# A change to a kernel

A Trainium2 kernel in Tile for eight cores. Each change is traced through the code before it is run; then its result is given, and at the end why.

## The reference

~~~python
import math
import jax, jax.numpy as jnp
from jax import lax
import numpy as np
D_MODEL = 2048
BATCH = 1
SEQ = 256
DEPTH = 1
N_MEM = 256
CONV_WIDTH = D_MODEL // 2
CONV_K = 3
HG_HEADS = 8
HG_KEY_DIM = 128
HG_VAL_DIM = D_MODEL // 2 // HG_HEADS
HG_FWIDTH = HG_HEADS * HG_KEY_DIM
HG_VWIDTH = HG_HEADS * HG_VAL_DIM
HG_CHUNK = 64
LOG_TINY = 1e-30
MEM_HEADS = 4
MEM_HEAD_DIM = D_MODEL // 2 // MEM_HEADS
MEM_WIDTH = MEM_HEADS * MEM_HEAD_DIM
BRANCH_WIDTH = D_MODEL // 2
N_BRANCH = 3
FFN_DIM = 256 * (-(-8 * D_MODEL // (3 * 256)))
RMS_EPS = 1e-6
IN_SPLITS = [CONV_WIDTH, CONV_WIDTH, CONV_WIDTH,
             HG_FWIDTH, HG_FWIDTH, HG_VWIDTH, HG_VWIDTH,
             MEM_WIDTH,
             D_MODEL, D_MODEL, D_MODEL]
N_IN = sum(IN_SPLITS)
kernel_name = 'hybrid_conv_hgrn2_memxattn_block'
def rms_norm(x, w):
    xf = x.astype(jnp.float32)
    y = xf * lax.rsqrt(jnp.mean(xf * xf, axis=-1, keepdims=True) + RMS_EPS)
    return (y * w.astype(jnp.float32)).astype(x.dtype)
def causal_dwconv3(u, w):
    s = u.shape[1]
    up = jnp.pad(u, ((0, 0), (CONV_K - 1, 0), (0, 0)))
    return up[:, :s] * w[0] + up[:, 1:s + 1] * w[1] + up[:, 2:] * w[2]
def hgrn2_chunked(q, k, v, log_f):
    bsz, s, h, dk = q.shape
    dv = v.shape[-1]
    n = s // HG_CHUNK
    def chunks(a):
        a = a.astype(jnp.float32).reshape(bsz, n, HG_CHUNK, h, a.shape[-1])
        return jnp.moveaxis(a, 1, 0)
    qc, kc, vc = chunks(q), chunks(k), chunks(v)
    bc = jnp.cumsum(chunks(log_f), axis=2)
    mask = jnp.tril(jnp.ones((HG_CHUNK, HG_CHUNK), dtype=bool))[None, :, :, None, None]
    def step(state, inp):
        qi, ki, vi, bi = inp
        o_inter = jnp.einsum('bchk,bhkv->bchv', qi * jnp.exp(bi), state)
        diff = bi[:, :, None] - bi[:, None, :]
        decay = jnp.where(mask, jnp.exp(jnp.minimum(diff, 0.0)), 0.0)
        scores = jnp.einsum('bihk,bijhk,bjhk->bhij', qi, decay, ki)
        o_intra = jnp.einsum('bhij,bjhv->bihv', scores, vi)
        b_last = bi[:, -1]
        k_to_end = ki * jnp.exp(b_last[:, None] - bi)
        state = jnp.exp(b_last)[..., None] * state + jnp.einsum('bjhk,bjhv->bhkv', k_to_end, vi)
        return state, o_inter + o_intra
    s0 = jnp.zeros((bsz, h, dk, dv), jnp.float32)
    _, o = lax.scan(step, s0, (qc, kc, vc, bc))
    return jnp.moveaxis(o, 0, 1).reshape(bsz, s, h, dv)
def setup_float32(seed: int = 0) -> dict:
    key = jax.random.key(0)
    ks = jax.random.split(key, 20)
    def nrm(k, shape, scale):
        return jax.random.normal(k, shape, jnp.float32) * scale
    def gain(k):
        return 1.0 + nrm(k, (DEPTH, D_MODEL), 0.02)
    return {
        'x': nrm(ks[0], (BATCH, SEQ, D_MODEL), 1.0),
        'mem': nrm(ks[1], (BATCH, N_MEM, D_MODEL), 1.0),
        'w_in': nrm(ks[2], (DEPTH, D_MODEL, N_IN), D_MODEL ** -0.5),
        'conv_mix_w': nrm(ks[3], (DEPTH, CONV_K, CONV_WIDTH), CONV_K ** -0.5),
        'hg_lower_bounds': nrm(ks[4], (DEPTH, HG_FWIDTH), 0.1),
        'hg_norm_w': 1.0 + nrm(ks[5], (DEPTH, HG_VWIDTH), 0.02),
        'w_mem_kv': nrm(ks[6], (DEPTH, D_MODEL, 2 * MEM_WIDTH), D_MODEL ** -0.5),
        'w_branch': nrm(ks[7], (DEPTH, N_BRANCH, BRANCH_WIDTH, D_MODEL), BRANCH_WIDTH ** -0.5),
        'w_out': nrm(ks[8], (DEPTH, D_MODEL, D_MODEL), D_MODEL ** -0.5),
        'norm_mix_pre': gain(ks[9]),
        'norm_mix_post': gain(ks[10]),
        'norm_mem': gain(ks[11]),
        'norm_ffn_pre': gain(ks[12]),
        'norm_ffn_post': gain(ks[13]),
        'w_ffn_up': nrm(ks[14], (DEPTH, D_MODEL, 2 * FFN_DIM), D_MODEL ** -0.5),
        'conv_ffn_w': nrm(ks[15], (DEPTH, CONV_K, FFN_DIM), CONV_K ** -0.5),
        'conv_ffn_b': nrm(ks[16], (DEPTH, FFN_DIM), 0.01),
        'w_ffn_down': nrm(ks[17], (DEPTH, FFN_DIM, D_MODEL), FFN_DIM ** -0.5),
    }
def reference_float32(x, mem, w_in, conv_mix_w, hg_lower_bounds, hg_norm_w, w_mem_kv, w_branch, w_out,
              norm_mix_pre, norm_mix_post, norm_mem, norm_ffn_pre, norm_ffn_post,
              w_ffn_up, conv_ffn_w, conv_ffn_b, w_ffn_down):
    bsz, s, _ = x.shape
    dt = x.dtype
    lb_soft = jax.nn.softmax(hg_lower_bounds.astype(jnp.float32), axis=0)
    lb_all = jnp.cumsum(lb_soft, axis=0) - lb_soft[0]
    split_idx = list(np.cumsum(IN_SPLITS)[:-1])
    for l in range(DEPTH):
        h = rms_norm(x, norm_mix_pre[l])
        proj = jnp.einsum('bsd,dn->bsn', h, w_in[l])
        (cb, cc, cv, hq, hf, hi, hg, mq, ga, gb, gm) = jnp.split(proj, split_idx, axis=-1)
        y_a = cb * causal_dwconv3(cc * cv, conv_mix_w[l])
        q = jax.nn.silu(hq).reshape(bsz, s, HG_HEADS, HG_KEY_DIM) * (HG_KEY_DIM ** -0.5)
        lb = jnp.clip(lb_all[l], 0.0, 1.0).reshape(HG_HEADS, HG_KEY_DIM)
        zf = hf.astype(jnp.float32).reshape(bsz, s, HG_HEADS, HG_KEY_DIM)
        log_f = jnp.logaddexp(jnp.log(lb + LOG_TINY), jnp.log1p(-lb) + jax.nn.log_sigmoid(zf))
        k = -jnp.expm1(log_f)
        vin = hi.reshape(bsz, s, HG_HEADS, HG_VAL_DIM)
        o = hgrn2_chunked(q, k, vin, log_f)
        o = o * lax.rsqrt(jnp.mean(o * o, axis=-1, keepdims=True) + RMS_EPS)
        o = o * hg_norm_w[l].astype(jnp.float32).reshape(HG_HEADS, HG_VAL_DIM)
        y_b = (o.reshape(bsz, s, HG_VWIDTH) * jax.nn.silu(hg.astype(jnp.float32))).astype(dt)
        mh = rms_norm(mem, norm_mem[l])
        mk, mv = jnp.split(jnp.einsum('bmd,dn->bmn', mh, w_mem_kv[l]), 2, axis=-1)
        qh = mq.reshape(bsz, s, MEM_HEADS, MEM_HEAD_DIM)
        kh = mk.reshape(bsz, N_MEM, MEM_HEADS, MEM_HEAD_DIM)
        vh = mv.reshape(bsz, N_MEM, MEM_HEADS, MEM_HEAD_DIM)
        sc = jnp.einsum('bshd,bmhd->bhsm', qh, kh).astype(jnp.float32) * (MEM_HEAD_DIM ** -0.5)
        p = jax.nn.softmax(sc, axis=-1).astype(dt)
        y_m = jnp.einsum('bhsm,bmhd->bshd', p, vh).reshape(bsz, s, MEM_WIDTH)
        merged = (jax.nn.sigmoid(ga) * jnp.einsum('bsc,cd->bsd', y_a, w_branch[l, 0])
                  + jax.nn.sigmoid(gb) * jnp.einsum('bsc,cd->bsd', y_b, w_branch[l, 1])
                  + jax.nn.sigmoid(gm) * jnp.einsum('bsc,cd->bsd', y_m, w_branch[l, 2]))
        mix_out = jnp.einsum('bsd,de->bse', merged, w_out[l])
        x = x + rms_norm(mix_out, norm_mix_post[l])
        h2 = rms_norm(x, norm_ffn_pre[l])
        up_g, up_v = jnp.split(jnp.einsum('bsd,df->bsf', h2, w_ffn_up[l]), 2, axis=-1)
        act = jax.nn.gelu(causal_dwconv3(up_g, conv_ffn_w[l]) + conv_ffn_b[l], approximate=True) * up_v
        ffn_out = jnp.einsum('bsf,fd->bsd', act, w_ffn_down[l])
        x = x + rms_norm(ffn_out, norm_ffn_post[l])
    return x
_drawn_inputs = setup_float32
def setup_float32(seed=0):
    import zlib
    import numpy as np
    out = dict(_drawn_inputs(seed))
    spreads = {}
    factors = {'hg_norm_w': 27.154,
     'norm_mix_post': 3.478,
     'norm_mem': 8.0,
     'norm_ffn_pre': 3.504,
     'norm_ffn_post': 16.631,
     'conv_ffn_b': 24.296}
    for name, (base, spread) in spreads.items():
        noise = np.random.default_rng([zlib.crc32(name.encode()), seed]).standard_normal(out[name].shape)
        drawn = base * np.exp(spread * noise) if base else spread * noise
        out[name] = __import__('jax').numpy.asarray(drawn.astype(out[name].dtype))
    for name, factor in factors.items():
        out[name] = (out[name] * factor).astype(out[name].dtype)
    return out
def setup_inputs():
    return {k: jnp.asarray(v).astype(jnp.bfloat16) for k, v in setup_float32(0).items()}
def reference(**inputs):
    out = reference_float32(**{k: v.astype(jnp.float32) for k, v in inputs.items()})
    return jax.tree.map(lambda v: v.astype(jnp.bfloat16), out)
~~~

## The kernel

This version passes the check below. Parts that the changes do not touch are left out, as marked.

~~~python
import numpy as np
import concourse.bass as bass
from concourse import mybir
from concourse.libnrt import CoreAddress, get_dma_mask_from_physical
F32 = mybir.dt.float32
BF = mybir.dt.bfloat16
I8 = mybir.dt.int8
ACTF = mybir.ActivationFunctionType
ALU = mybir.AluOpType
AX = mybir.AxisListType
ALL = ("core_a", "core_b", "hbm")
GROUPS = [list(range(8))]
EPS = 1e-6
TINY = 1e-30
LN2 = 0.6931471805599453
def input_shard_spec():
    return {
        "mem": (None, ALL, None),
        "conv_mix_w": (None, None, ALL),
        "hg_lower_bounds": (None, ALL),
        "hg_norm_w": (None, ALL),
        "w_branch": (None, None, None, ALL),
        "w_out": (None, ALL, None),
        "conv_ffn_w": (None, None, ALL),
        "conv_ffn_b": (None, ALL),
        "w_ffn_down": (None, ALL, None),
    }
def kernel(tc, ins, outs):
    nc = tc.nc
    V, S, PE, GP, SP = nc.vector, nc.scalar, nc.tensor, nc.gpsimd, nc.sync
# ... lines 31 to 41 left out
    with contextlib.ExitStack() as st:
# ... lines 43 to 50 left out
        def ps(shape, dt=F32):
            if ring[0] is not None:
                ring[0] = 1 - ring[0]
            return pp.tile(shape, dt, name="ps", tag="pd" if ring[0] else "ps")
        def big(shape, dt, nm):
            return tp.tile(shape, dt, name=nm, tag="rr", bufs=3)
        warm = cp.tile([128, 512], BF, name="warm")
        V.memset(warm[:], 0.0)
        def keep_warm(n, w=512):
            p = ps([128, 512])
            for _ in range(n):
                PE.matmul(p[:, 0:w], lhsT=warm[:, 0:128], rhs=warm[:, 0:w], start=True, stop=True)
        keep_warm(5)
        idones = cp.tile([128, 256], BF, name="idones")
        ident, ones = idones[:, 0:128], idones[:, 128:256]
        def select(ap, pattern, base, mult, op=ALU.is_ge):
            GP.affine_select(out=ap, in_=ap, pattern=pattern, compare_op=op, fill=0.0, base=base, channel_multiplier=mult)
# ... lines 68 to 70 left out
        stgA = cp.tile([16, 128], BF, name="stgA")
        S.dma_start(out=stgA[:], in_=ins["norm_mix_pre"][0].rearrange("(k p) -> k p", p=128))
        xin = xp.tile([128, 2, 2048], BF, name="xin", tag="x8")
        for t in range(2):
            S.dma_start(out=xin[:, t, 1024:2048], in_=ins["x"][0, 128 * t:128 * t + 128, 1024:2048])
        stf = cp.tile([4, 704], BF, name="stf")
# ... lines 77 to 79 left out
        blk = cp.tile([128, 2, 128], F32, name="blk")
        masks = cp.tile([128, 7, 128], I8, name="masks")
        stg = cp.tile([64, 128], BF, name="stg")
        fo = tp.tile([128, 2, 256], F32, name="fo", tag="fo")
        sc = tp.tile([128, 2, 128], BF, name="sc")
        u = tp.tile([128, 258], F32, name="u")
# ... lines 86 to 108 left out
        def cvec(val, nm):
            t = cp.tile([128, 1], F32, name=nm)
            V.memset(t[:], val)
            return t
        epst, two50, ln50, mhalf = cvec(EPS, "epst"), cvec(2.0 ** -50, "two50"), cvec(-50.0 * LN2, "ln50"), cvec(-0.5, "mhalf")
        zero = cvec(0.0, "zero")
        onesf = cp.tile([128, 128], F32, name="onesf")
        V.memset(onesf[:], 1.0)
        bulk = []
        ready = {}
        def load(dst, src, after=None, depth=2, last=True):
            i = SP.dma_start(out=dst, in_=src)
            if after is not None:
                tc.add_manual_dep(i.ins, after.ins.name,
                                  mybir.DependencyInfo(mybir.DependencyClass.Sync, mybir.DependencyReason.DATA),
                                  reason="behind an exchange")
            if len(bulk) >= 7:
                tc.add_manual_dep(i.ins, bulk[-depth].ins.name,
                                  mybir.DependencyInfo(mybir.DependencyClass.Sync, mybir.DependencyReason.DATA),
                                  reason="few bulk loads in flight")
            if last:
                bulk.append(i)
        def chunk(name):
            return wp.tile([128, 16, 256], BF, name=name, tag="w")
        def cols(name, src, off, depth=2):
            t = chunk(name)
            r = src[:, bass.ds(off, 256)].rearrange("(k p) n -> p k n", p=128)
            for h in range(2):
                load(t[:, 8 * h:8 * h + 8, :], r[:, 8 * h:8 * h + 8, :], None, depth)
            return t
        memo = tp.tile([128, 512], BF, name="memo", tag="m1")
        def load_x(t, h):
            load(xin[:, t, 1024 * h:1024 * h + 1024], ins["x"][0, 128 * t:128 * t + 128, 1024 * h:1024 * h + 1024])
# ... lines 142 to 148 left out
        rF = cp.tile([128, 256], F32, name="rF")
        rI = cp.tile([128, 256], F32, name="rI")
        rQ, rG, rV, rCB, rCC, rCV = [cp.tile([128, 256], BF, name="r" + n) for n in ("Q", "G", "V", "CB", "CC", "CV")]
        kT = cp.tile([128, 2, 256], BF, name="kT")
        kR = tp.tile([128, 2, 256], BF, name="kR", tag="m3")
        vA, vB = [tp.tile([128, 256], BF, name=n, tag=g) for n, g in (("vA", "ym"), ("vB", "yb"))]
        qT = cp.tile([128, 2, 256], BF, name="qT")
        yr = [cp.tile([128, 8, 256], BF, name="yr%d" % b) for b in range(3)]
        mixr = [cp.tile([128, 8, 256], BF, name="mixr%d" % t) for t in range(2)]
        h2r = [cp.tile([128, 2, 8, 8, 16], BF, name="h2r%d" % t) for t in range(2)]
        mT = xp.tile([128, 8, 8, 32], BF, name="mT", tag="x8")
# ... lines 160 to 162 left out
        def pair_send(slot, sends, arrive, count=32):
            sem = cc.sems[slot]
            for arm in tc.SwitchCoreId([mybir.EngineType.Pool], n=128):
                phys = arm.pa.phys
                for dst, src, j in sends(phys % 2):
                    to = CoreAddress.from_physical(phys - phys % 2 + j)
                    cc.remote_dma(dst, src, remote_sem=sem, pid=to.pnc, routing_id=to.rid,
                                  dma_engine_mask=get_dma_mask_from_physical(phys, phys - phys % 2 + j))
            cc.wait_inc(sem, count, acquire=[t for t in arrive])
        def halves(e, even, odd):
            return lambda par: [((odd if par else even)[:], e[:, j, :], j) for j in range(2)]
        junk = big([128, 2048], BF, "junk")
        def trans(h, t):
            pts = [ps([128, n, 128], BF) for n in (5, 3)]
            for k in range(8):
                kk = 8 * h + k
                PE.transpose(pts[k // 5][:, k % 5, :], xin[:, t, 128 * kk:128 * (kk + 1)], ident)
            V.tensor_tensor(hT[:, 8 * h:8 * h + 5, 128 * t:128 * (t + 1)], pts[0][:],
                            gx[:, 8 * h:8 * h + 5].unsqueeze(2).to_broadcast([128, 5, 128]), ALU.mult)
            for k in range(3):
                kk = 8 * h + 5 + k
                S.activation(hT[:, kk, 128 * t:128 * (t + 1)], pts[1][:, k, :], ACTF.Copy, scale=gx[:, kk:kk + 1])
        def squares(h, t, on_act):
            v = xin[:, t, 1024 * h:1024 * h + 1024]
            if on_act:
                S.activation(junk[:, 0:1024], v, ACTF.Square, accum_out=ssh[:, h, t:t + 1])
            else:
                V.scalar_tensor_tensor(junkv[:, 0:1024], v, 1.0, v, ALU.mult, ALU.mult, accum_out=ssh[:, h, t:t + 1])
        pstA = ps([128, 16], BF)
        PE.transpose(pstA[:], stgA[:], ident[0:16, 0:16])
        gx = cp.tile([128, 16], F32, name="gx")
        V.tensor_copy(gx[:], pstA[:])
        hT = tp.tile([128, 16, 256], BF, name="hT", tag="hT")
        ssx = cp.tile([128, 2], F32, name="ssx")
        ssh = cp.tile([128, 2, 2], F32, name="ssh")
        junkv = big([128, 2048], BF, "junkv")
        ssm = cp.tile([128, 1], F32, name="ssm")
        rm = cp.tile([128, 1], F32, name="rm")
        FT = [(384, 64), (448, 128), (576, 128), (0, 128), (128, 128), (256, 128)]
        def proj2(w, rhs, between={}):
            p = [ps([128, 256]) for _ in range(2)]
            for h in range(2):
                for c in range(2):
                    for k in range(8 * h, 8 * h + 8):
                        PE.matmul(p[c][:], lhsT=w[:, k, 128 * c:128 * c + 128], rhs=rhs(k), start=(k == 0), stop=(k == 15))
                    if 2 * h + c in between:
                        between[2 * h + c]()
            return p
        def xk(k):
            return hT[:, k, :]
        par = cp.tile([128, 64], F32, name="par")
        gm = par[:, 16:32]
        rt = cp.tile([128, 2], F32, name="rt")
        dg = tp.tile([128, 2, 128], F32, name="dg")
        mnb = tp.tile([128, 512], BF, name="mnb", tag="m2")
        def stats():
            pst = ps([128, 64], BF)
            PE.transpose(pst[:], stg[:], ident[0:64, 0:64])
            S.activation(rt[:], ssx[:], ACTF.Ln, bias=epst[:], scale=1.0 / 2048)
            S.activation(rt[:], rt[:], ACTF.Exp, scale=-0.5)
            for t in range(2):
                V.tensor_scalar(dg[:, t, :], ident, rt[:, t:t + 1], None, ALU.mult)
            V.tensor_copy(par[:], pst[:])
        def mem_stats():
            prm = ps([128, 1])
            PE.matmul(prm[:], lhsT=blk[:, 0, :], rhs=ssm[:], start=True, stop=True)
            S.activation(rm[:], prm[:], ACTF.Ln, bias=epst[:])
            S.activation(rm[:], rm[:], ACTF.Exp, scale=-0.5)
        def mem_part():
# ... lines 232 to 236 left out
            for k in range(4):
                V.tensor_tensor(ms.rearrange("p (q k) t -> p k t q", q=4)[:, k, :, :],
                                pmt[:].rearrange("p k (t q) -> p k t q", q=4)[:, k, :, :],
                                gm.rearrange("p (q k) -> p k q", q=4)[:, k, :].unsqueeze(1).to_broadcast([128, 32, 4]),
                                ALU.mult)
            ready["ms"] = GP.tensor_copy(ms8[:, 2:8, :].rearrange("p (h j) f -> p h (j f)", j=2),
                                        ms8[:, 0:2, :].rearrange("p j f -> p (j f)").unsqueeze(1).to_broadcast([128, 3, 512]))
            n_ = cc.remote_dma_broadcast_einops(
# ... lines 245 to 258 left out
        def scaled(p, dt, middle=None):
            e = big([128, 2, 256], dt, "e") if dt == F32 else t2.tile([128, 2, 256], dt, name="e")
            for c in range(2):
                ready["e"] = V.tensor_tensor(e[:, c, :], p[c][:], Rx[:], ALU.mult)
                if c == 0 and middle is not None:
                    middle()
            return e
        lb = cp.tile([128, 8], F32, name="lb")
# ... lines 267 to 275 left out
        Rx = cp.tile([128, 256], F32, name="Rx")
        def spread():
            pr = ps([128, 256])
            PE.matmul(pr[:], lhsT=onesf[:], rhs=dg[:].rearrange("p a b -> p (a b)"), start=True, stop=True)
            S.copy(Rx[:], pr[:])
            e1 = scaled(p1, F32)
            S.activation(junk[:, 0:512], memo[:], ACTF.Square, accum_out=ssm[:])
            pair_send(0, halves(e1, rF, rI), [rF[:], rI[:]])
        p2 = proj2(wP2, xk, {0: spread, 2: mem_stats})
        e2 = scaled(p2, BF, lambda: V.tensor_scalar(mnb[:], memo[:], rm[:], None, ALU.mult))
        pair_send(1, halves(e2, rQ, rG), [rQ[:], rG[:]])
        ready2 = ready["e"]
        def t1(nm, shape=(128, 256), dt=F32):
            return tp.tile(list(shape), dt, name=nm, tag=nm)
        def silu_a(z):
            zc = t2.tile([128, 256], F32, name="zc", tag="f1", bufs=4)
            V.tensor_scalar(zc[:], z, -40.0, None, ALU.max)
            S.activation(zc[:], zc[:], ACTF.Exp, scale=-1.0)
            S.activation(zc[:], zc[:], ACTF.Ln, bias=1.0)
            S.activation(zc[:], zc[:], ACTF.Exp, scale=-1.0)
            return zc
# ... lines 297 to 302 left out
        wP3 = chunk("wP3")
        for h, dep in enumerate((ready2, ready["ms"])):
            load(wP3[:, 8 * h:8 * h + 8, :],
                 w_mkv[bass.ds(parity * 1024, 1024), bass.ds(hd * 256 + 1024 * h, 256)].rearrange("(k p) n -> p k n", p=128), dep)
# ... lines 307 to 328 left out
        X = tp.tile([128, 7, 256], F32, name="X", tag="X")
        G = tp.tile([128, 7, 256], BF, name="G", tag="G")
        def decay(l, w, eng=None):
            eng = eng or V
            nb = 128 // w
            bv = bt[:].rearrange("p (n h w) -> p n h w", h=2, w=w)
            xv = X[:, l, :].rearrange("p (n h w) -> p n h w", h=2, w=w)
            ref = bv[:, :, 0, w - 1:w].to_broadcast([128, nb, w])
            eng.tensor_tensor(xv[:, :, 0, :], ref, bv[:, :, 0, :], ALU.subtract)
            eng.tensor_tensor(xv[:, :, 1, :], bv[:, :, 1, :], ref, ALU.subtract)
        def pair_gram(l, w):
            def vw(t):
                return t.rearrange("p (n h w) -> p n h w", h=2, w=w)
            xv, gv = vw(X[:, l, :]), vw(G[:, l, :])
            V.tensor_tensor(gv[:, :, 0, :], xv[:, :, 0, :], vw(kt[:])[:, :, 0, :], ALU.mult)
            V.tensor_tensor(gv[:, :, 1, :], xv[:, :, 1, :], vw(qt[:])[:, :, 1, :], ALU.mult)
        zq = silu_a(rQ[:])
        LW = (64, 32, 16, 8, 4, 2)
        nref = cp.tile([128, 2], F32, name="nref")
# ... lines 348 to 375 left out
        e4 = scaled(p4, BF)
        pair_send(3, lambda p: [(rCB[:], e4[:, j, :], j) if p else
                                (qT[:].rearrange("p a b -> p (a b)"), e4[:].rearrange("p a b -> p (a b)"), j)
                                for j in range(2)], [qT[:], rCB[:]])
# ... lines 380 to 392 left out
        def tok_major(src, dst):
            p = ps([128, 2, 128], BF)
            for t in range(2):
                PE.transpose(p[:, t, :], src[:, 128 * t:128 * t + 128], ident)
            S.copy(dst[:], p[:])
# ... lines 398 to 414 left out
        def mem_proj(h):
            p = ps([128, 2, 256])
            for c in range(2):
                for k in range(8):
                    PE.matmul(p[:, c, :], lhsT=wP3[:, 8 * h + k, 128 * c:128 * c + 128], rhs=mT[:, :, k, :],
                              start=(k == 0), stop=(k == 7))
            e = t2.tile([128, 2, 256], BF, name="e")
            S.copy(e[:], p[:])
            return p, e
        pk, ek = mem_proj(0)
        pair_send(2, lambda p: [(kR[:].rearrange("p a b -> p (a b)"), ek[:].rearrange("p a b -> p (a b)"), 1 - p)], [kR[:]], 16)
        tok_major(rIb, vt)
        grams()
        pv, ev = mem_proj(1)
        pair_send(13, lambda p: [((vB if p else vA)[:], ev[:, j, :], j) for j in range(2)], [vA[:], vB[:]])
        def keep_scores(l):
            V.copy_predicated(sc[:], masks[:, l, :].unsqueeze(1).to_broadcast([128, 2, 128]), pgs[l // 2][:, l % 2, :, :])
        gt = [cp.tile([128, 3, 2, 128], BF, name="gt%d" % t) for t in range(2)]
        def gate(zg, b, c, tok):
            sl = slice(128 * tok, 128 * tok + 128)
            p = ps([128, 128])
            for k in range(16):
                PE.matmul(p[:], lhsT=wG[b][:, k, 128 * c:128 * c + 128], rhs=hT[:, k, sl], start=(k == 0), stop=(k == 15))
            V.tensor_tensor(zg[:, b, c, :], p[:], Rx[:, sl], ALU.mult)
        zg0 = tp.tile([128, 3, 2, 128], F32, name="zg", tag="zg")
        zg1 = tp.tile([128, 3, 2, 128], F32, name="zg1", tag="zg1")
        for l in range(7):
            keep_scores(l)
        sgg = tp.tile([128, 256], F32, name="sgg", tag="m2")
        V.scalar_tensor_tensor(sgg[:], rG[:], 1.0, zs[:], ALU.mult, ALU.mult)
        def gather_y(b, src):
            sem = cc.sems[5 + b]
            n = cc.remote_dma_broadcast_einops(yr[b][:], src[:], remote_sem=sem, repeat="R p f -> S p R f")
            cc.wait_inc(sem, n, acquire=[yr[b][:]])
# ... lines 449 to 459 left out
        ro = tp.tile([128, 256], F32, name="ro", tag="m1")
# ... lines 461 to 463 left out
        yb = tp.tile([128, 256], BF, name="yb", tag="Lf")
# ... lines 465 to 477 left out
        for t in range(2):
            mx = t2.tile([128, 1], F32, name="mx")
            V.reduce_max(mx[:], pscs[t][:], axis=AX.X)
            V.tensor_scalar(mx[:], mx[:], -1.0 / 16, None, ALU.mult)
            pe_ = t2.tile([128, 256], F32, name="pe_", tag="f1", bufs=4)
            sm = t2.tile([128, 1], F32, name="sm")
# ... lines 484 to 486 left out
        for pe_, sm in pes:
            V.reciprocal(sm[:], sm[:])
            pb = t2.tile([128, 256], BF, name="pb", tag="hb", bufs=3)
# ... lines 490 to 498 left out
        fpar = cp.tile([128, 64], F32, name="fpar")
        V.tensor_copy(fpar[0:64, 0:4], psf[0:64, 0:4])
        V.tensor_copy(fpar[:, 4:24], psf[:, 4:24])
        pT = tp.tile([128, 2, 256], BF, name="pT", tag="m3")
# ... lines 503 to 511 left out
        ym = tp.tile([128, 256], BF, name="ym", tag="l2")
# ... lines 513 to 518 left out
        gb = tp.tile([128, 6, 258], F32, name="gb", tag="X")
        V.memset(gb[:, :, 0:2], 0.0)
        upr = w_up.rearrange("(k p) n -> p k n", p=128)
        wUx = [wp.tile([128, 8, 384], BF, name="wUx%d" % q, tag="w") for q in range(2)]
        wUh = [wp.tile([128, 6, 640], BF, name="wUh%d" % q, tag="w") for q in range(3)]
        wUv = [wp.tile([128, 8, 384], BF, name="wUv%d" % q, tag="w") for q in range(2)]
        def up_load(dst, k0, nk, c0, n, after=None):
            load(dst, upr[:, k0:k0 + nk, bass.ds(pid * 704 + c0, n)], after, 3)
        def up_x(q, after=None, hs=(0, 4)):
            for h in hs:
                up_load(wUx[q][:, h:h + 4, :], 8 * q + h, 4, 0, 384, after)
        def up_h(q, h, after=None, part=None):
            nk = 4 if q == 2 else 6
            a, b = (0, nk) if part is None else ((0, 3), (3, 6))[part]
            up_load(wUh[q][:, a:b, 320 * h:320 * h + 320], 6 * q + a, b - a, 5632 * h + 384, 320, after)
        def up_v(hs, after=None):
            for h, q in hs:
                up_load(wUv[h][:, q:q + 4, :], 8 * h + q, 4, 5632, 384, after)
        wX = big([128, 16, 128], BF, "wX")
        def adjoin(q, copy):
            nk = 4 if q == 2 else 6
            copy(wX[:, 6 * q:6 * q + nk, :].rearrange("p k (s c) -> p k s c", s=2),
                 wUh[q][:, 0:nk, :].rearrange("p k (s c) -> p k s c", s=2)[:, :, :, 0:64])
        def up_w(c0, value, k):
            if c0 < 384:
                return (wUv if value else wUx)[k // 8][:, k % 8, c0:c0 + 128]
            if c0 == 384:
                return wX[:, k, :]
            w = wUh[min(k // 6, 2)][:, k - 6 * min(k // 6, 2), :]
            return w[:, c0 - 384 + 320 * value:c0 - 256 + 320 * value]
        wD = []
        def down_load(c):
            t = chunk("wD%d" % c) if c < 2 else tp.tile([128, 16, 256], BF, name="wD2", tag="hT")
            tv = t[:].rearrange("p a b -> p (a b)").rearrange("p (k n) -> p k n", k=2)
            for k in range(2):
                wD.append(tv[:, k, :])
                r0, n = FT[2 * c + k]
                if n == 64:
                    src = w_dn[r0:r0 + n, :].rearrange("p (g c) -> p g c", g=8)
                    for i in range(2):
                        load(tv[64 * i:64 * i + 64, k, 0:1024].rearrange("p (g c) -> p g c", g=8),
                             src[:, :, 128 * i:128 * i + 128], ready["hs"], 4)
                else:
                    load(tv[0:n, k, :], w_dn[r0:r0 + n, :], ready["hs"], 4)
        up_x(0, None, (0,))
        gains = {}
        xres = cp.tile([128, 2, 256], BF, name="xres")
        def gain(name):
            gains[name] = cp.tile([128, 256], BF, name="r_" + name)
            src = ins[name][0:1, :].rearrange("o (g c) -> o g c", g=8).to_broadcast([16, 8, 256])
            load(gains[name][:], src, None, 4, False)
        def residual(t):
            load(xres[:, t, :], ins["x"][0, bass.ds(pid * 16 + 128 * t, 16), :].rearrange("t (g c) -> (t g) c", g=8),
                 None, 4, False)
# ... lines 573 to 577 left out
        def send_parts(part, rr, slot):
            n = cc.remote_dma_broadcast_einops(
                rr, part[:], remote_sem=cc.sems[slot], rearrange="R (S t) (g c) -> S (t g) R c",
                sizes=dict(S=8, t=16, g=8, c=256))
            cc.wait_inc(cc.sems[slot], n, acquire=[rr])
        def sum_parts(rr):
            pm = ps([128, 256])
            for r in range(8):
                PE.matmul(pm[:], lhsT=ident, rhs=rr[:, r, :], start=(r == 0), stop=(r == 7))
            return pm
        def rstd_a(v, bufs=2):
            sq = t2.tile([128, 256], BF, name="sqj", tag="hb", bufs=3)
            ss = t2.tile([128, 1], F32, name="ssq", tag="ssq%d" % bufs, bufs=bufs)
            S.activation(sq[:, 0:v.shape[1]], v, ACTF.Square, accum_out=ss[:])
            return ss
        def rstd_b(*ss, pr=None):
            pr = ps([128, 1]) if pr is None else pr
            for i, v in enumerate(ss):
                PE.matmul(pr[:], lhsT=blk[:, 1, :], rhs=v[:], start=(i == 0), stop=(i == len(ss) - 1))
            return pr
        def rstd_c(pr, on_act):
            r = t2.tile([128, 1], F32, name="rsd")
            if on_act:
                S.activation(r[:], pr[:], ACTF.Abs_reciprocal_sqrt, bias=epst[:])
            else:
                V.tensor_scalar(r[:], pr[:], EPS, None, ALU.add)
                GP.tensor_tensor(r[:], r[:], mhalf[:], ALU.pow)
            return r
        x1 = tp.tile([128, 2, 256], F32, name="x1", tag="fo")
        def merge_start():
            return ps([128, 2, 2, 128]), ps([128, 2, 128])
        def merge_b(t, c, b, pm):
            ts = slice(128 * t, 128 * t + 128)
            if t == 0:
                dst = pm[1][:, c, :] if b == 2 else pm[0][:, b, c, :]
            else:
                key = (2, c) if b == 2 else b
                if key not in pm:
                    pm[key] = ps([128, 128] if b == 2 else [128, 2, 128])
                dst = pm[key][:] if b == 2 else pm[key][:, c, :]
            for k in range(8):
                w = wBr[b][:, (8 if b == 1 else 0) + k, 128 * c:128 * c + 128]
                PE.matmul(dst, lhsT=w, rhs=yr[b][:, k, ts], start=(k == 0), stop=(k == 7))
        def weigh_a(t, pm):
            pr = t2.tile([128, 3, 2, 128], F32, name="mpr", bufs=1)
            V.scalar_tensor_tensor(pr[:, 0:2, :, :], gt[t][:, 0:2, :, :], 1.0, pm[0][:], ALU.add, ALU.mult)
            return pr
        def weigh_s(pr):
            V.tensor_tensor(pr[:, 0, :, :], pr[:, 0, :, :], pr[:, 1, :, :], ALU.add)
        def weigh_b(t, pm, pr):
            V.scalar_tensor_tensor(pr[:, 2, :, :], gt[t][:, 2, :, :], 1.0, pm[1][:], ALU.add, ALU.mult)
        def weigh_c(pr, mg):
            V.tensor_tensor(mg[:], pr[:, 0, :, :], pr[:, 2, :, :], ALU.add)
        def send_cols(part, dst, c0, w, sem):
            rr = dst.rearrange("p r f -> p (r f)")[:, 8 * c0:8 * (c0 + w)].rearrange("p (r c) -> p r c", r=8)
            n = cc.remote_dma_broadcast_einops(
                rr, part[:, 8 * c0:8 * (c0 + w)], remote_sem=sem, rearrange="R (S t) (g c) -> S (t g) R c",
                sizes=dict(S=8, t=16, g=8, c=w))
            return c0, w, rr, sem, n
        def sum_cols(pm, c0, w, rr, sem, n_, o=None):
            o = c0 if o is None else o
            cc.wait_inc(sem, n_, acquire=[rr])
            for r in range(8):
                PE.matmul(pm[:, o:o + w], lhsT=ident, rhs=rr[:, r, :], start=(r == 0), stop=(r == 7))
        def mix_out(t, mg):
# ... lines 643 to 645 left out
            def mm(k, h, g0, ng, p):
                rhs = wOv[:, k, :].rearrange("p (g c) -> p g c", g=8)[:, g0:g0 + ng, 128 * h:128 * h + 128]
                PE.matmul(p[:], lhsT=mg[:, k, :], rhs=rhs, start=(k == 0), stop=(k == 1))
# ... lines 649 to 651 left out
            for h, g0, ng, eng, p in units:
                mm(1, h, g0, ng, p)
                o = part[:, 1024 * h:1024 * h + 1024].rearrange("p (g c) -> p g c", g=8)[:, g0:g0 + ng, :]
                if eng is S:
                    ready["part"] = S.mul(o, p[:], 0.5)
                else:
                    V.tensor_scalar(o, p[:], 0.5, None, ALU.mult)
# ... lines 659 to 661 left out
        def chain1(t, sends, fill=None):
            pg = t2.tile([128, 256], F32, name="pg", tag="f1", bufs=4)
# ... lines 664 to 668 left out
            else:
# ... lines 670 to 674 left out
                a = t2.tile([128, 6, 128], F32, name="sumh", tag="mpr", bufs=1)
                q = [t2.tile([128, 2, 128], F32, name="sumq", tag="f1", bufs=4) for _ in range(2)]
# ... lines 677 to 706 left out
            h2 = t2.tile([128, 256], BF, name="h2", tag="hb", bufs=3)
# ... lines 708 to 715 left out
            hs = t2.tile([128, 2, 8, 16], BF, name="hs")
            for c in range(2):
                ready["hs"] = V.tensor_copy(hs[:, c, :, :], pt[:, c, :].rearrange("p (t g) -> p g t", g=8))
                sem = cc.sems[(10 if c == 0 else 16) + t]
                dst = h2r[t][:, c, :, :, :].rearrange("p r g t -> p r (g t)")
                n = cc.remote_dma_broadcast_einops(dst, hs[:, c, :, :].rearrange("p g t -> p (g t)"),
                                                   remote_sem=sem, repeat="R p f -> S p R f")
                cc.wait_inc(sem, n, acquire=[dst])
            yield
        mg0 = t2.tile([128, 2, 128], BF, name="mg")
# ... lines 726 to 737 left out
        def fill0():
            weigh_1(0)
            merge_b(1, 0, 1, pm1)
            merge_b(1, 1, 1, pm1)
            merge_b(1, 0, 2, pm1)
        wa1 = t2.tile([128, 3, 2, 128], F32, name="mpr", bufs=1)
        mg1 = t2.tile([128, 2, 128], BF, name="mg")
        def weigh_1(b):
            V.scalar_tensor_tensor(wa1[:, b, :, :], gt[1][:, b, :, :], 1.0, pm1[b][:], ALU.add, ALU.mult)
        def weigh_2(c):
            V.scalar_tensor_tensor(wa1[:, 2, c, :], gt[1][:, 2, c, :], 1.0, pm1[2, c][:], ALU.add, ALU.mult)
            V.tensor_tensor(mg1[:, c, :], wa1[:, 0, c, :], wa1[:, 2, c, :], ALU.add)
        ch = chain1(0, mix_out(0, mg0), fill0)
        up_load(wUx[0][:, 6:8, :], 6, 2, 0, 384, ready["part"])
        up_x(1, ready["part"])
        up_h(0, 0, ready["part"])
        up_load(wUh[0][:, 0:5, 320:640], 0, 5, 5632 + 384, 320, ready["part"])
        S.activation(gt[1][:, 0:2, :, :], zg1[:, 0:2, :, :], ACTF.Tanh, scale=0.5)
        S.activation(gt[1][:, 2, 0, :], zg1[:, 2, 0, :], ACTF.Tanh, scale=0.5)
        gate(zg1, 2, 1, 1)
        pm1 = {}
        S.activation(gt[1][:, 2, 1, :], zg1[:, 2, 1, :], ACTF.Tanh, scale=0.5)
        S.preload_act_table_set("abs_reciprocal_sqrt_and_small")
        merge_b(1, 0, 0, pm1)
        next(ch)
        merge_b(1, 1, 0, pm1)
        for _ in range(3):
            next(ch)
        weigh_1(1)
        weigh_s(wa1)
        next(ch)
        merge_b(1, 1, 2, pm1)
        weigh_2(0)
        next(ch)
        weigh_2(1)
        next(ch)
        up_load(wUh[0][:, 5:6, 320:640], 5, 1, 5632 + 384, 320, ready["hs"])
        up_load(wUh[1][:, 0:1, 0:320], 6, 1, 384, 320, ready["hs"])
        ch1 = chain1(1, mix_out(1, mg1))
        up_load(wUh[1][:, 1:6, 0:320], 7, 5, 384, 320, ready["part"])
        up_h(1, 1, ready["part"])
        for h in range(2):
            up_h(2, h, ready["part"])
        up_v(((0, 0), (0, 4)))
        ffnr = xp.tile([128, 2, 8, 256], BF, name="ffnr", tag="x8")
        fr = xp.tile([128, 2, 8, 256], BF, name="fr", tag="x8")
        act = tp.tile([128, 2, 6, 128], BF, name="act", tag="G")
        def up_tile(t, c0, value, p=None, ks=range(16)):
            p = ps([128, 128])[:] if p is None else p
            for k in ks:
                PE.matmul(p.rearrange("p (r t) -> p r t", r=8), lhsT=up_w(c0, value, k),
                          rhs=h2r[t][:, k % 2, :, k // 2, :], start=(k == 0), stop=(k == 15))
            return p
        conv0, value0 = {}, {}
        def taps0(c):
            return lambda: conv0[c][0]()
        def gelu0(c):
            return lambda: conv0[c][1]()
        def up_half(t, between):
            b0 = 128 * t
            ge = tp.tile([128, 6, 128], F32, name="ge", tag="zg1" if t else "zg")
            pv = {}
            late = []
            def flush():
                while late:
                    late.pop()()
            def gate_out(c, p):
                n = FT[c][1]
                if n == 64:
                    pv[c] = p
                    value0[0] = lambda: value_out(0, p)
                S.copy(gb[0:n, c, 2 + b0:130 + b0], p[0:n, :])
                cv_ = ge[0:n, c, :]
                def tap(i):
                    return fpar[0:n, 4 * c + i:4 * c + i + 1]
                S.activation(cv_, p[0:n, :], ACTF.Identity, bias=fpar[0:n, 4 * c + 3:4 * c + 4], scale=tap(2))
                flush()
                def taps():
                    for j in (1, 0):
                        V.scalar_tensor_tensor(cv_, gb[0:n, c, b0 + j:b0 + j + 128], tap(j), cv_, ALU.mult, ALU.add)
                def gelu():
                    S.activation(cv_, cv_, ACTF.Gelu_apprx_tanh)
                if t:
                    taps()
                    late.append(gelu)
                else:
                    conv0[c] = taps, gelu
            def value_out(c, p):
                n = FT[c][1]
                for o in range(0, 128, n):
                    V.tensor_tensor(act[o:o + n, t, c, :], p[128 - n:128, :], ge[0:n, c, :], ALU.mult)
            def group(name, cs, value, splits):
                ptiles = [ps([128, 128])[:] for _ in cs] if len(splits) > 1 else [None] * len(cs)
                for s, ks in enumerate(splits):
                    for j, c in enumerate(cs):
                        ptiles[j] = up_tile(t, FT[c][0], value, ptiles[j], ks)
                        between(name, s, j, 0)
                        if s == len(splits) - 1:
                            if name == "v" and t == 0:
                                value0[c] = lambda c=c, p=ptiles[j]: value_out(c, p)
                            else:
                                (value_out if value else gate_out)(c, ptiles[j])
                            between(name, s, j, 1)
                    yield
            r16 = range(16)
            whole = [r16]
            if t == 0:
                yield from group("g", (3, 4, 5), False, [r16[0::2], r16[1::2]])
                thirds = [r16[:6], r16[6:12], r16[12:]]
                gh = group("h", (1, 2), False, thirds)
                gv = group("v", (1, 2), True, thirds)
                gz = group("z", (0,), False, thirds)
                for g in (gh, gv, gz) * 3:
                    next(g)
                yield from group("x", (3, 4, 5), True, [r16[:4], r16[4:8], r16[8:12], r16[12:]])
            else:
                yield from group("g", (3, 4, 5), False, [r16[0::2], r16[1::2]])
                yield from group("h", (1, 2, 0), False, whole)
                yield from group("v", (1,), True, whole)
                flush()
                value_out(0, pv[0])
                yield from group("w", (2,), True, whole)
                yield from group("x", (3, 4, 5), True, whole)
        def down_start():
            return [pp.tile([128, 512], F32, name="pd", tag="pd") for _ in range(4)]
        def down_mm(t, pds, c, q, dst=None, piece=(0, 64)):
            if FT[c][1] == 64:
                a, n, o = 64 * (q // 2), 128, 64 * (q % 2)
            else:
                a, n, o = 0, 256, 64 * q
            b = a + FT[c][1]
            c0, w = piece
            dst = pds[q][:] if dst is None else dst
            rhs = wD[c][a:b, 0:8 * n].rearrange("p (g c) -> p g c", g=8)[:, :, o + c0:o + c0 + w]
            PE.matmul(dst.rearrange("p (g c) -> p g c", c=w), lhsT=act[a:b, t, c, :], rhs=rhs,
                      start=(c == 0), stop=(c == 5))
        def down_out(pds, q, dst):
            p = pds[q][:].rearrange("p (g c) -> p g c", g=8)
            return S.copy(dst, p) if q % 2 == 0 else V.tensor_copy(dst, p)
        def down_part(t, pds, cs):
            for c in cs:
                for q in (0, 2, 1, 3):
                    down_mm(t, pds, c, q)
        def down_end(t, pds):
            part = big([128, 2048], BF, "part")
            for q in range(4):
                for c in (4, 5):
                    down_mm(t, pds, c, q)
                down_out(pds, q, part[:].rearrange("p (g c) -> p g c", g=8)[:, :, 64 * q:64 * q + 64])
            return part
        def down_tail(pds, between):
            part = big([128, 2048], BF, "parts")
            last = [ps([128, 256]) for _ in range(2)]
            for q in (0, 2, 1):
                down_mm(1, pds, 0, q)
            for i in range(2):
                down_mm(1, pds, 0, 3, last[i][:], (32 * i, 32))
            for c in (1, 2, 3):
                for q in range(2):
                    down_mm(1, pds, c, q)
                if c == 3:
                    between()
            pa = part[:, 0:1024].rearrange("p (g c) -> p g c", g=8)
            for q in range(2):
                for c in (4, 5):
                    down_mm(1, pds, c, q)
                down_out(pds, q, pa[:, :, 64 * q:64 * q + 64])
            sends = [send_cols(part, ffnr[:, 1, :, :], 0, 128, cc.sems[1])]
            for c in range(1, 6):
                down_mm(1, pds, c, 2)
            down_out(pds, 2, part[:, 1024:1536].rearrange("p (g c) -> p g c", g=8))
            sends.append(send_cols(part, ffnr[:, 1, :, :], 128, 64, cc.sems[5]))
            for i in range(2):
                for c in range(1, 6):
                    down_mm(1, pds, c, 3, last[i][:], (32 * i, 32))
                ready["part"] = (V.tensor_copy, S.copy)[i](part[:, 1536 + 256 * i:1792 + 256 * i], last[i][:])
                sends.append(send_cols(part, ffnr[:, 1, :, :], 192 + 32 * i, 32, cc.sems[(6, 9)[i]]))
            return sends
        CUTS = ((0, 32), (32, 64), (64, 96), (96, 128))
        def finish(t, pm, *ss):
            pr = rstd_b(*ss)
            pg = t2.tile([128, 256], F32, name="pg", tag="f1", bufs=4)
            c = 0
            for p in pm:
                e = c + p.shape[1]
                V.tensor_tensor(pg[:, c:e], p, gains["norm_ffn_post"][:, c:e], ALU.mult)
                c = e
            r = rstd_c(pr, True)
            fin = t2.tile([128, 256], BF, name="fin", tag="hb", bufs=3)
            ready["fin%d" % t] = V.scalar_tensor_tensor(fin[:], pg[:], r[:], x1[:, t, :], ALU.mult, ALU.add)
            cuts = CUTS if t else ((0, 128),)
            for i, (a, b) in enumerate(cuts):
                sem = cc.sems[(3, 4, 7, 8, 9)[i] if t else 2]
                n = cc.remote_dma_broadcast_einops(fr[a:b, t, :, :], fin[a:b, :], remote_sem=sem, repeat="R p f -> S p R f")
                cc.wait_inc(sem, n, acquire=[fr[a:b, t, :, :]])
        def store(t, a, b, eng, after=None):
            dst = out[0, 128 * t:128 * t + 128, :].rearrange("(R t) (g c) -> t g R c", R=8, g=8)[a // 8:b // 8]
            i = eng.dma_start(out=dst.rearrange("t g R c -> (t g) R c"), in_=fr[a:b, t, :, :])
            if after is not None:
                tc.add_manual_dep(i.ins, after.ins.name,
                                  mybir.DependencyInfo(mybir.DependencyClass.Sync, mybir.DependencyReason.DATA),
                                  reason="behind an exchange")
        def during_up(*at):
            def step():
                next(ch1)
            todo = {
                ("g", 1, 0, 0): [step],
                ("g", 1, 2, 1): [step, lambda: adjoin(0, V.tensor_copy)],
                ("z", 0, 0, 0): [step, step, step, lambda: adjoin(1, V.tensor_copy)],
                ("v", 1, 1, 0): [step, lambda: S.preload_act_table_set("gelu_apprx_tanh_and_others"),
                                 lambda: adjoin(2, V.tensor_copy), step],
                ("h", 2, 1, 0): [step, lambda: up_v(((1, 0), (1, 4)), ready["hs"]), taps0(3)],
                ("h", 2, 1, 1): [gelu0(3)],
                ("z", 2, 0, 1): [
                                 taps0(1), taps0(2), gelu0(1), gelu0(2)],
                ("x", 1, 1, 0): [lambda: value0[1](), taps0(0), lambda: value0[2](), gelu0(0), lambda: value0[0](),
                                 taps0(4), gelu0(4), taps0(5), gelu0(5)],
            }
            for f in todo.get(at, ()):
                f()
        u0 = up_half(0, during_up)
        for _ in range(4):
            next(u0)
        for c in range(3):
            down_load(c)
        gain("norm_ffn_post")
        hook = [lambda *at: None]
        u1 = up_half(1, lambda *at: hook[0](*at))
        next(u1)
        next(u1)
        for _ in u0:
            pass
        ring[0] = None
        hold.__exit__(None, None, None)
        hold = tc.collective(replica_groups=GROUPS, sems=10, shared_outs=[ffnr[:], fr[:]])
        cc = hold.__enter__()
        pd0, sum0 = [], []
        rr = ffnr[:, 0, :, :]
        def down_0(*at):
            if at == ("h", 0, 2, 1):
                down_part(0, pd0, (0, 1, 2, 3))
            if at == ("v", 0, 0, 1):
                send_parts(down_end(0, pd0), ffnr[:, 0, :, :], 0)
            if at == ("w", 0, 0, 0):
                S.preload_act_table_set("abs_reciprocal_sqrt_and_small")
            if at == ("w", 0, 0, 1):
                sum0.append(big([128, 4, 256], F32, "rsa"))
                for i in (0, 2):
                    V.tensor_tensor(sum0[0][:, i:i + 2, :], rr[:, i:i + 2, :], rr[:, i + 4:i + 6, :], ALU.add)
            if at == ("x", 0, 0, 1):
                a = sum0[0]
                V.tensor_tensor(a[:, 0:2, :], a[:, 0:2, :], a[:, 2:4, :], ALU.add)
                sum0.append(t2.tile([128, 256], F32, name="rsum", tag="f1", bufs=4))
                V.tensor_tensor(sum0[1][:], a[:, 0, :], a[:, 1, :], ALU.add)
                sum0.append(rstd_a(sum0[1][:]))
        hook[0] = down_0
        pd0.extend(down_start())
        for _ in u1:
            pass
        pd1 = down_start()
        sends = down_tail(pd1, lambda: finish(0, [sum0[1][:]], sum0[2]))
        pms, sss = [], []
        for i, a in enumerate(sends):
            if i == 2:
                keep_warm(1, 256)
                store(0, 0, 128, SP, ready["part"])
            if i < 3:
                pms.append(ps([128, a[1] if i < 2 else 64]))
            sum_cols(pms[-1], *a, 32 if i == 3 else 0)
            if i != 2:
                sss.append(rstd_a(pms[-1][:], 3))
        finish(1, [p[:] for p in pms], *sss)
        for i, (a, b) in enumerate(CUTS):
            store(1, a, b, SP)
        hold.__exit__(None, None, None)
~~~

## The check

Each version is built for the chip and then run in the instruction-level simulator with its race detector on. The run must end, and the outputs must be finite and agree with the reference within bounds. A version can fail by a data race, a semaphore race, a deadlock, NaN or inf, wrong values, a read of memory that it has not written, or a refusal by the build. The simulator fills memory that was never written with NaN and refuses most reads of bytes that still belong to an earlier tile. Tile gives a tile its slot at its first write; tiles of one tag take their slots in the order in which the code first writes them, while other ready work may be reordered; a deadlock over slots is found when the kernel is built.

## Change 1, to the kernel above

~~~diff
--- before.py
+++ after.py
@@ -946,8 +946,7 @@
                 ("z", 0, 0, 0): [step, step, step, lambda: adjoin(1, V.tensor_copy)],
                 ("v", 1, 1, 0): [step, lambda: S.preload_act_table_set("gelu_apprx_tanh_and_others"),
                                  lambda: adjoin(2, V.tensor_copy), step],
-                ("h", 2, 1, 0): [step, lambda: up_v(((1, 0), (1, 4)), ready["hs"]), taps0(3)],
-                ("h", 2, 1, 1): [gelu0(3)],
+                ("v", 2, 0, 0): [step, lambda: up_v(((1, 0), (1, 4)), ready["hs"]), taps0(3), gelu0(3)],
                 ("z", 2, 0, 1): [
                                  taps0(1), taps0(2), gelu0(1), gelu0(2)],
                 ("x", 1, 1, 0): [lambda: value0[1](), taps0(0), lambda: value0[2](), gelu0(0), lambda: value0[0](),
~~~

### Trace

1. The diff has one hunk, inside the `todo` table of `during_up`. The key `("h", 2, 1, 0)`, with `step`, the `up_v(((1, 0), (1, 4)), ready["hs"])` call and `taps0(3)`, disappears. The key `("h", 2, 1, 1)`, with `gelu0(3)`, disappears. A new key `("v", 2, 0, 0)` holds all four in that order. It touches the last `next(ch1)` (the `hs` tile, `h2r[1]`, the sems of that send), the load of `wUv[1]` (tag `w`), and chunk 3 of `ge`. No shape, index or semaphore number changes.

2. Is the new key ever reached? In `up_half(0, during_up)`, `for g in (gh, gv, gz) * 3: next(g)` runs h0, v0, z0, h1, v1, z1, h2, v2, z2. `group("v", (1, 2), True, thirds)` has three splits, so s=2 exists, and j=0 is c=1. `between(name, s, j, 0)` follows `up_tile`, so `("v", 2, 0, 0)` fires exactly once. The second half uses `hook[0]`, not `during_up`.

3. Order before: matmuls of h2 c=2, `step`, `up_v`, `taps0(3)`, `gate_out(2)`, `gelu0(3)`, matmuls of v2 c=1. Order after: matmuls of h2 c=2, `gate_out(2)`, matmuls of v2 c=1 (k 12 to 15), `step`, `up_v`, `taps0(3)`, `gelu0(3)`. Only `gate_out(2)` and one group of four matmuls change sides.

4. Does the count of `next(ch1)` still fit? There is one at g1, one at g1 end, three at z0, two at v1 and one at the new place, eight in all as before. The body of `chain1` is partly left out, but its sequence of yields is consumed in the same order. The last resumed piece therefore still contains what it contained.

5. `up_v` reads `ready["hs"]` through its argument when the lambda is called. The call comes after `step` in the list, so the name refers to the same instruction as before. Nothing in `gate_out` or `value_out` sets `ready`.

6. Does `wUv[1]` arrive before its readers in program order? `up_w` uses `wUv` only for `c0 < 384`, that is c = 3, 4, 5, with index `k // 8`. The v group has c0 = 448 and 576 and reads `wUh`. In the x group, s=0 covers k 0 to 3 and s=1 covers k 4 to 7, both from `wUv[0]`; s=2 starts at k=8 and reads `wUv[1]`. The loads stand before all of x, so the write-read dependency is recorded.

7. Could the slot order of tag `w` close a cycle? The first writes remain `wUv[0]`, `wUv[1]`, then `wD0` and `wD1` from `down_load`. The moved load crosses no other SP load. Whichever older tile holds its slot, its readers are still traced at least as early relative to the load. No new wait arises.

8. PSUM: `ps` flips `ring[0]`, so an allocation crossing another could swap tags. The h, v and z tiles are made when each group starts, at s=0, by `ptiles = [ps([128, 128])[:] for _ in cs]`. `gate_out` and the v2 `up_tile` call allocate nothing, because p is passed. Any `ps` inside the last step keeps its parity and its place in the sequence. The v2 matmuls now stand before that step, and they write a tile already holding its slot, so they need nothing from it.

9. Is chunk 3 ready? `conv0[3]` is stored by `gate_out(3)` in g, s=1, along with `gb[:, 3]` and the Identity write of `ge[:, 3]`. `taps0(3)` reads and rewrites that chunk, and `gelu0(3)` follows. Its consumer is `value_out(3)` in x, s=3. Chunk 2, written by the crossed `gate_out(2)`, uses other columns of `gb` and `ge`; its taps still come at `("z", 2, 0, 1)`.

10. Activation table: `S.preload_act_table_set("gelu_apprx_tanh_and_others")` is at `("v", 1, 1, 0)`, before the new place. The Trainium skill's ScalarE page says copy and identity are in every set, so moving `gate_out(2)` ahead of the step costs no set.

11. Remote sends: the last step issues the `hs` sends on `cc.sems[11]` and `cc.sems[17]`, each followed by its `wait_inc`. No other collective call lies between the old and new positions, so Pool keeps its order on all eight cores. Readers of `h2r[1]` are in `up_half(1)`, traced later.

12. Weighing: no fault was found. The riskiest moved access is the late load of `wUv[1]`, closed by `up_w` reading it only from x, s=2, with `k // 8` equal to 1. The move only delays work among independent neighbours, so a pass is forecast.

Verdict before the run: it passes the check (chance of passing: 95 in 100).

### Result

The version passed the check.

## Why change 1 passed

A near version gave wrong values:

~~~text
AssertionError: relative error 2.200036e-01 > 2e-2
assert 0.22000363923386862 < 0.02
~~~

From that version to this one:

~~~diff
--- before.py
+++ after.py
@@ -947,6 +947,5 @@
                 ("v", 1, 1, 0): [step, lambda: S.preload_act_table_set("gelu_apprx_tanh_and_others"),
                                  lambda: adjoin(2, V.tensor_copy), step],
-                ("v", 2, 0, 0): [step, lambda: up_v(((1, 0), (1, 4)), ready["hs"]), taps0(3)],
-                ("h", 2, 1, 1): [gelu0(3)],
+                ("v", 2, 0, 0): [step, lambda: up_v(((1, 0), (1, 4)), ready["hs"]), taps0(3), gelu0(3)],
                 ("z", 2, 0, 1): [
                                  taps0(1), taps0(2), gelu0(1), gelu0(2)],
~~~

The easiest thing to break was the order on chunk 3 of `ge`. `gate_out(3)` writes `cv_` with the Identity activation (bias and tap 2). `taps` then adds taps 1 and 0 into `cv_` in place, and `gelu` rewrites `cv_` in place with `Gelu_apprx_tanh`. Both closures touch the same bytes, and Tile orders them as they are traced, so the table order is the arithmetic. The line that keeps it right is `taps0(3), gelu0(3)` together under `("v", 2, 0, 0)`.

The near version left `gelu0(3)` under `("h", 2, 1, 1)`. `for g in (gh, gv, gz) * 3` runs the third h split before the third v split, so gelu ran on the bias-plus-tap-2 sum and the other two taps were added after it. Nothing there is unwritten or unordered: the values are finite but wrong, for 128 features of the first token half on each core. That fits the relative error of 2.200036e-01, although the message does not name the chunk. The rule comes from the code: gelu applies to the finished convolution.

The other moved work stays ahead of its readers. `wUv[1]` is first read at the third x split, where `k // 8` becomes 1.

On a chip. No chip run of this version is shown, and a pass in the simulator leaves that open.

The trace in hindsight. The forecast was right. Steps 3 and 9 decided it: gelu follows taps on chunk 3, before `value_out(3)`. Step 12 names the load of `wUv[1]` as the riskiest access, while the near version shows that the order of taps and gelu was the more fragile point; step 9 records that order without asking what its reversal would do. The recount agrees: eight calls of `next(ch1)`, four matmuls for k 12 to 15, semaphores 11 and 17. Steps 4, 8 and 11 lean on left-out lines of `chain1`, and the pass settles those for this check.

To carry over. When callbacks that update one tile in place are moved between keys of a schedule table, run the interleaved generators by hand and check that each pair still fires in its arithmetic order, here the convolution taps before gelu. Dependency tracking preserves the traced order, even when that order is wrong.
